# A change to a kernel

A Trainium2 kernel in raw Bass. Each change is traced through the code before it is run; then its result is given, and at the end why.

## The inputs

From the reference program:

~~~python
D_MODEL = 1024
BATCH = 1
SEQ = 512
DEPTH = 2
GRID_W = 64
CTX_LEN = 256
EPS = 1e-6
NEG = -1e30
Q_BLOCK = 128
ROPE_DIM = 64
ROPE_THETA = 10000.0
A_HEADS = 8
A_KV_HEADS = 2
A_HEAD_DIM = ROPE_DIM
A_WINDOW = 128
B_HEADS = 4
B_HEAD_DIM = ROPE_DIM
C_HEADS = 4
C_Q_RANK = 256
C_KV_RANK = 128
C_NOPE_DIM = 128
C_ROPE_DIM = ROPE_DIM
C_V_DIM = 128
D_HEADS = 8
D_HEAD_DIM = 64
D_WIN_ROWS = 8
D_WIN_COLS = 16
MIX_EVEN = A_HEADS * A_HEAD_DIM + B_HEADS * 2 * B_HEAD_DIM
MIX_ODD = C_HEADS * C_V_DIM + D_HEADS * D_HEAD_DIM
EVEN_SPLITS = (A_HEADS * A_HEAD_DIM, A_KV_HEADS * A_HEAD_DIM, A_KV_HEADS * A_HEAD_DIM, B_HEADS * 2 * B_HEAD_DIM, B_HEADS * 2 * B_HEAD_DIM, B_HEADS * 2 * B_HEAD_DIM, MIX_EVEN)
ODD_SPLITS = (C_Q_RANK, C_KV_RANK, C_ROPE_DIM, D_HEADS * D_HEAD_DIM, D_HEADS * D_HEAD_DIM, D_HEADS * D_HEAD_DIM, MIX_ODD)
IN_EVEN = sum(EVEN_SPLITS)
IN_ODD = sum(ODD_SPLITS)
HEAD_DIM = 64
LRU_WIDTH = 512
LRU_BLOCKS = 8
LRU_BLOCK = LRU_WIDTH // LRU_BLOCKS
def setup_inputs(seed=0):
    out = dict(first_inputs(seed))
    for name, value in second_inputs(seed + 1).items():
        if name != "x":
            out[name + "_2"] = value
    return out
def setup_inputs(seed=0):
    import zlib
    import numpy as np
    out = dict(_drawn_inputs(seed))
    spreads = {}
    factors = {'ev_norm_g': 6.452,
     'ev_b_ada': 2.707,
     'ev_a_sink': 8.0,
     'ev_b_lambda': 8.0,
     'ev_b_subln_g': 7.434,
     'od_norm_g': 8.0,
     'od_b_ada': 4.064,
     'od_c_q_norm_g': 8.0,
     'od_c_kv_norm_g': 8.0,
     'od_d_rpb': 8.0,
     'l0_norm_mix_2': 3.319,
     'l0_norm_ffn_2': 4.245,
     'l0_mod_b_2': 3.597,
     'l0_conv_b_2': 8.0,
     'l0_lru_ba_2': 8.0,
     'l0_lru_bx_2': 8.0,
     'l0_cmp_pe_k_2': 8.0,
     'l0_cmp_w1_k_2': 4.308,
     'l0_cmp_w2_k_2': 4.307,
     'l1_norm_mix_2': 5.349,
     'l1_norm_ffn_2': 4.345,
     'l1_mod_b_2': 5.687}
    for name, (base, spread) in spreads.items():
        noise = np.random.default_rng([zlib.crc32(name.encode()), seed]).standard_normal(out[name].shape)
        drawn = base * np.exp(spread * noise) if base else spread * noise
        out[name] = jnp.asarray(drawn.astype(out[name].dtype))
    for name, factor in factors.items():
        out[name] = (out[name] * factor).astype(out[name].dtype)
    return out
~~~

## The kernel

This version passes the check below. Parts that the changes do not touch are left out, as marked.

~~~python
from contextlib import ExitStack
import numpy as np
import concourse.bass as bass
from concourse import mybir
F32 = mybir.dt.float32
F32R = mybir.dt.float32r
ALU = mybir.AluOpType
ACT = mybir.ActivationFunctionType
AXX = mybir.AxisListType.X
NEG = -1e30
LOW = -3e38
EPS = 1e-6
# ... lines 13 to 124 left out
class Cursor:
    def __init__(self):
        self.i = 0
        self.allowed = {"ev"}
# ... lines 129 to 136 stand in the diff
                         ("l1_vw", 1, 1088), ("l1_in", 7, 2048), ("l1_out", 4, 2048), ("l1_gu", 22, 2048),
                         ("l1_wd", 12, 2048)):
        for j in EV_ORDER if name == "ev_in" else range(nch):
            plan.append((name, j, n))
    return plan
PLAN = _ring_plan()
FIRST = {}
for _i, (_name, _j, _n) in enumerate(PLAN):
    FIRST.setdefault(_name, _i)
def _is_split(i):
    return PLAN[i][0] in SPLIT or PLAN[i][0] == "ev_in" and PLAN[i][1] < 3
# ... lines 148 to 156 left out
def _ada_steps():
    loads, steps, after = [], [], {}
    i = 0
    for st, (w, c0, cds, g) in STAGES.items():
        for grp in range(6):
            for j in range(2):
                for kh in range(2):
                    loads.append((w, (c0 // 256 + grp * 2 + j) * 2 + kh))
# ... lines 165 to 171 left out
            for j in range(2):
                for kh in range(2):
                    steps.append(("chunk", st, grp, kind, cds, rows, j, kh, i))
                    i += 1
            steps.append(("sum", st, grp, kind, cds, rows, 0, 0, i))
            steps.append(("apply", st, grp, kind, cds, rows, 0, 0, i))
            after[st, grp] = len(steps)
    return loads, steps, after
# ... lines 180 to 190 left out
LOC, ALLT = ((0, 512),), ((0, 512), (512, 256))
def program(nc, A, out_d):
    ctx = ExitStack()
    with ctx:
# ... lines 195 to 217 left out
        act_value, act_exp = signal("act_value"), signal("act_exp")
        dve_value, dve_mod, dve_max, dve_probs = (
            signal(n) for n in ("dve_value", "dve_mod", "dve_max", "dve_probs"))
# ... lines 221 to 286 left out
        def Ht(k, a=0, b=768):
# ... lines 288 to 423 left out
        cq = lambda k, a, b: WK[:, 2048 + k * 512 + a:2048 + k * 512 + b]
        ckv = lambda k, a, b: WK[:, 3072 + a:3072 + b]
        sqw = lambda k, a, b: WK[:, 3840 + k * 768 + a:3840 + k * 768 + b]
        kr = lambda a, b: Bg(a, b)
        qn = lambda h, a, b: Bg(768 + h * 512 + a, 768 + h * 512 + b)
        qr = lambda j, a, b: Bg(2816 + j * 512 + a, 2816 + j * 512 + b)
# ... lines 430 to 480 left out
        def units_s():
            units = []
            for t in range(4):
                ob = 6 + t % 2
                for n in range(4):
                    nk = (n + 1) * 128
                    for br in range(3):
# ... lines 488 to 504 left out
                        units.append(dict(**heads, nk=31 if br == 0 else nk, masks=[m, m], scale=0.125, pv=pv,
                                          gate=Bg(g0, g0 + 2), valid=(br == 0 and n == 0), first=br == 0,
# ... lines 507 to 589 left out
        def tensor(pe):
# ... lines 591 to 603 left out
            def ada(n):
                for _ in range(n):
                    if cur.i == len(ADA_STEPS) or not ada_step():
                        break
# ... lines 608 to 618 left out
            def ada_apply(st, grp, kind, cds, rows):
                for n, cd in zip(rows, cds):
# ... lines 621 to 627 left out
                    else:
                        b = next_bank(event, [(act_value, ("gate", st, grp, cd))])
                        pe.matmul(bank(b), ones, a, True, True)
                    pe.then_inc(pe_product, event)
            def norm_mod(st, groups, by):
                for f in range(8):
                    for gi, tl in enumerate(groups):
                        b = next_bank(("turn", st, f, gi), by(f, gi))
                        for i, t in enumerate(tl):
# ... lines 637 to 647 left out
            def chunk_done(i):
                pe_product.at["chunk", i] = pe_product.n
            def fm_split(st, i, m, tag, t, by, segs=LOC, then=None):
                Wh, Wl = split_weights(i, 8)
                c = slice(m * 128, (m + 1) * 128)
                for gi, (s0, n) in enumerate(segs):
                    b = next_bank(("p", tag, t, s0), by(s0))
                    for k in range(8):
                        pe.wait_ge(rest_signal(i), ("rest", i, k // 4))
                        wait_h(st, k, gi)
                        hh, hl = Hh(st, k, s0, s0 + n), Hl(st, k, s0, s0 + n)
                        pe.matmul(bank(b, 0, n), Wh(k, c), hh, k == 0, False)
# ... lines 660 to 667 stand in the diff
                for t in tiles:
                    b = next_bank(("p", tag, t, 0), by(t))
                    for k in range(8):
                        pe.wait_ge(rest_signal(i), ("rest", i, k // 4))
# ... lines 672 to 677 left out
            def fm(i, ks_, m, tag, t, by, segs, src, ready, then=None):
                W = ring_view(i, ks_)
                pe.wait_ge(ring_in[i % NRING], ("ring", i))
                for gi, (s0, n) in enumerate(segs):
                    b = next_bank(("p", tag, t, s0), by(s0))
                    for k in range(ks_):
                        ready(k, gi)
# ... lines 685 to 692 stand in the diff
                for t in tiles:
                    b = next_bank(("p", tag, t, 0), by(t))
                    for k in range(ks_):
                        ready(k, 0 if t < 4 else 1)
                        pe.matmul(bank(b, 0, ncol), src(k, t * 128, (t + 1) * 128), W[:, k, c0:c0 + ncol], k == 0,
                                  k == ks_ - 1)
                    pe.then_inc(pe_product, ("p", tag, t, 0))
            def copied(tag, t, s0):
# ... lines 701 to 709 stand in the diff
                b = next_bank(("rot", tag, t), [(dve_value, ("rs", tag, t))])
                pe.matmul(bank(b), rotT, WK[:, i * 1024:i * 1024 + 512], True, True)
                pe.then_inc(pe_product, ("rot", tag, t))
            def gated(tag, t):
                return lambda s0: [(dve_value, ("e", tag, t, s0))]
            def scores(tag, u, U):
# ... lines 716 to 720 left out
                for z in range(len(U["heads"][0])):
                    for h in range(nh):
                        col, w, pairs = U["heads"][h][z]
                        at = U["sb"][h] * 512 + col
                        for j, (l, r) in enumerate(pairs):
                            if l is None and nh == 1:
                                pe.wait_ge(pool_value, ("qz", tag, u))
                                l = QZ_at(u, U["halves"][h])
                            elif l is None:
                                l, r = U["q"][h], half(r, U["halves"][h])
# ... lines 731 to 733 left out
            def turned(tag, u, U):
                pe.wait_ge(dve_probs, ("probs", tag, u))
                for gi, g in enumerate(U["groups"]):
                    b = next_bank(("flip", tag, u, gi), [(act_value, ("pt", tag, u, gi))])
                    kw = U["pv"][g[0]][2]
                    for j, i in enumerate(g):
# ... lines 740 to 744 left out
            def products(tag, u, U):
                blocks, by = U["pv"], {}
                for i, z in enumerate(blocks):
# ... lines 748 to 753 left out
                for z, i in enumerate(order):
# ... lines 755 to 793 left out
            def sum_squares(key, srcs, n, by):
                b = next_bank(("sq", key), by)
                for t in range(n // 128):
                    for k, (sq, signal_, event) in enumerate(srcs):
                        pe.wait_ge(signal_, event)
                        pe.matmul(bank(b, t, t + 1), sq[:, t * 128:(t + 1) * 128], ones[:, 0:1], k == 0,
                                  k == len(srcs) - 1)
                pe.then_inc(pe_product, ("sq", key))
            def spread(key, sq, n, by):
                pe.wait_ge(dve_value, ("diag", key))
                b = next_bank(("spread", key), by)
                pe.matmul(bank(b, 0, n), ones, sq, True, True)
                pe.then_inc(pe_product, ("spread", key))
# ... lines 807 to 910 left out
            for j in range(2):
                for m in range(2):
                    t = 2 * j + m
                    fm_split("ev", j, m, "qa", t, roped("qa", t), ALLT, rotate)
                    ada(2)
                chunk_done(j)
            fm_split("ev", 2, 0, "ka", 0, roped("ka", 0), ALLT, rotate)
            tm_split("ev", 2, 128, 128, "va", lambda t: copied("va", t, 0), range(6))
            chunk_done(2)
# ... lines 920 to 924 left out
            for q, tag in enumerate(("qb", "kb")):
                for j in range(2):
                    i = 5 + 2 * q + j
                    for m in range(2):
                        t = 2 * j + m
                        fm(i, 8, m, tag, t, roped(tag, t), ALLT, Ht, whole, rotate)
                        ada(4)
                    chunk_done(i)
            for j in range(2):
                tm(9 + j, 8, 0, 256, ("vb", j), lambda t: copied(("vb", j), t, 0), range(6), Ht, whole)
                if j == 0:
                    ada(4)
                chunk_done(9 + j)
            close(of_pe, "proj B")
            since(pe, "proj B")
            def sub_norms(i):
                for at, step in diff_steps(i):
                    t, s0, n = UNITS["B"][at]["done"]
                    sq = sq_of(at, n)
                    if step == 0:
                        sum_squares(("B", at), [(sq, act_value, ("o2", "B", at))], n, [(dve_value, ("rs", ("B", at)))])
                    else:
                        spread(("B", at), sq, n, [(dve_value, ("sub", "B", at))])
# ... lines 948 to 951 left out
            out_proj("ev_out", range(6), lambda k: None)
# ... lines 953 to 957 left out
            close(of_pe, "norm od")
            h_od = lambda k, gi: wait_h("od", k, gi)
            i = FIRST["od_in1"]
# ... lines 961 to 1012 stand in the diff
            since(pe, "proj N")
            attention("N")
            ada_until(ADA_AFTER["od", 5])
            close(of_pe, "att N")
            since(pe, "att N")
            out_proj("od_out", range(4), lambda k: None)
# ... lines 1019 to 1023 left out
            for j in range(2):
                for m in range(2):
                    t = 2 * j + m
                    fm_split("l0m", FIRST["l0_in1"] + j, m, "ag", t, gated("ag", t))
                    ada(2)
                chunk_done(FIRST["l0_in1"] + j)
            for j in range(2):
                i = FIRST["l0_in1"] + 2 + j
# ... lines 1032 to 1035 left out
                chunk_done(i)
            for j in range(2):
                i = FIRST["l0_in1"] + 4 + j
# ... lines 1039 to 1041 left out
                chunk_done(i)
# ... lines 1043 to 1045 left out
            for j in range(2):
# ... lines 1047 to 1060 left out
                chunk_done(i)
# ... lines 1062 to 1065 left out
            chunk_done(i)
# ... lines 1067 to 1158 left out
        def scalar(act):
            cur = Cursor()
            def ada(n):
                for _ in range(n):
                    if cur.i == len(ADA_STEPS) or not ada_step():
                        break
# ... lines 1165 to 1167 left out
            def ada_step():
# ... lines 1169 to 1172 left out
                if what == "apply" and kind == 2:
                    for cd in cds:
# ... lines 1175 to 1180 left out
                        act.then_inc(act_value, ("gate", st, grp, cd))
# ... lines 1182 to 1205 left out
            def copy_out(tag, t, s0, n):
                if on_act(tag, t, s0):
                    act.wait_ge(pe_product, ("p", tag, t, s0))
                    act.activation(dest(tag, t, s0, n), product(tag, t, s0, n), ACT.Copy, scale=scaled(tag))
                    act.then_inc(act_value, ("e", tag, t, s0))
            def rope(tag, t, segs):
                r = ROPES.index((tag, t))
                act.wait_ge(pe_product, ("p", tag, t, 0))
                if r > 1:
                    act.wait_ge(dve_value, ("e", *ROPES[r - 2], 0))
                    act.wait_ge(pe_product, ("rot", *ROPES[r - 2]))
                act.activation(WK[:, r % 2 * 1024:r % 2 * 1024 + 512], product(tag, t, 0, 512), ACT.Copy,
                               scale=scaled(tag))
                act.then_inc(act_value, ("raw", tag, t))
                for s0, n in segs[1:]:
                    copy_out(tag, t, s0, n)
            def tanh_gate(tag, t, segs):
                for s0, n in segs:
                    act.wait_ge(pe_product, ("p", tag, t, s0))
                    act.activation(dest(tag, t, s0, n), product(tag, t, s0, n), ACT.Tanh, scale=0.5)
                    act.then_inc(act_value, ("tanh", tag, t, s0))
# ... lines 1227 to 1313 left out
            for key in ("c", "cc", "c2"):
                act.activation(cond_th[key], vec(key, 0, 8), ACT.Tanh, scale=0.5).then_inc(act_value, ("cond", key))
# ... lines 1316 to 1357 left out
            for t in range(6):
                copy_out("va", t, 0, 128)
# ... lines 1360 to 1367 left out
            for tag in ("qb", "kb"):
                for t in range(4):
                    rope(tag, t, ALLT)
                    ada(4)
            for j in range(2):
                for t in range(6):
                    copy_out(("vb", j), t, 0, 256)
# ... lines 1375 to 1378 left out
            def diff_out(tag, u, U):
# ... lines 1380 to 1387 left out
                act.then_inc(act_value, ("o2", tag, u))
# ... lines 1389 to 1392 left out
            for t in range(6):
                norm_tile("od", t, pool_value, ("x", "ev_out", "tile", t))
# ... lines 1395 to 1398 left out
            for f in range(8):
# ... lines 1400 to 1402 left out
                act.activation(Ht(f, 0, 512), bank(where["turn", "od", f, 0]), ACT.Identity,
# ... lines 1404 to 1407 left out
            for m in range(2):
                copy_out("cq", m, 0, 512)
            for k in range(2):
                act.wait_ge(act_value if on_act("cq", k, 0) else dve_value, ("e", "cq", k, 0))
                act.activation(sqw(k, 0, 512), cq(k, 0, 512), ACT.Square).then_inc(act_value, ("o2", "cq", k))
# ... lines 1413 to 1435 stand in the diff
            close(of_act, "att M")
            since(act, "att M")
            def place_bias(h):
# ... lines 1439 to 1443 left out
            for tag, segs in (("qd", LOC), ("kd", ALLT)):
                for t in range(4):
                    for s0, n in segs:
                        copy_out(tag, t, s0, n)
# ... lines 1448 to 1450 left out
            for j in range(2):
                for t in range(6):
                    copy_out(("vd", j), t, 0, 256)
# ... lines 1454 to 1464 left out
            for t in range(4):
                norm_tile("fin1", t, pool_value, ("x", "od_out", "tile", t))
# ... lines 1467 to 1474 left out
            for t in range(4):
                if t % 2 == 0:
                    round_chunk(FIRST["l0_in1"] + t // 2)
                    round_chunk(FIRST["l0_in1"] + t // 2 + 1)
# ... lines 1479 to 1482 left out
                act.activation(tmp, product("ag", t, 0, 512), ACT.Square).then_inc(act_value, ("o2", "ag", t))
# ... lines 1484 to 1611 left out
        def vector(dve):
# ... lines 1613 to 1615 left out
            def ada(n):
                for _ in range(n):
                    if cur.i == len(ADA_STEPS) or not ada_step():
                        break
# ... lines 1620 to 1675 left out
            def norm_tile(st, t):
                dve.wait_ge(pool_value, ("rs", st, t))
                dve.tensor_scalar(WK[:, t * 1024:(t + 1) * 1024], Xt(t), rsq[:, t:t + 1], None, ALU.mult)
                dve.then_inc(dve_value, ("xn", st, t))
            def final_norm(name, t):
                gb = GB[:, 15104:16128] if name == "fin1" else H[:, 0:1024]
                dve.wait_ge(fin_in[name], name)
                dve.wait_ge(pool_value, ("rs", name, t))
# ... lines 1684 to 1708 left out
            def copy_out(tag, t, s0, n):
                if not on_act(tag, t, s0):
                    dve.wait_ge(pe_product, ("p", tag, t, s0))
                    if scaled(tag) == 1.0:
                        dve.tensor_copy(dest(tag, t, s0, n), product(tag, t, s0, n))
                    else:
                        dve.tensor_scalar(dest(tag, t, s0, n), product(tag, t, s0, n), scaled(tag), None, ALU.mult)
                    dve.then_inc(dve_value, ("e", tag, t, s0))
            def copied(tag, t, s0):
                return act_value if on_act(tag, t, s0) else dve_value
            def rope(tag, t, segs):
                d, i = dest(tag, t, 0, 512), ROPES.index((tag, t)) % 2
                dve.wait_ge(pe_product, ("rot", tag, t))
                own(dve.tensor_tensor(d, bank(where["rot", tag, t]), sinT, ALU.mult).then_inc(
                    dve_value, ("rs", tag, t)))
                dve.wait_ge(pool_value, ("rc", tag, t))
                dve.tensor_tensor(d, d, WK[:, i * 1024 + 512:i * 1024 + 1024], ALU.add).then_inc(
                    dve_value, ("e", tag, t, 0))
                for s0, n in segs[1:]:
                    copy_out(tag, t, s0, n)
            def gate(tag, t, segs):
                for s0, n in segs:
                    d = dest(tag, t, s0, n)
                    dve.wait_ge(act_value, ("tanh", tag, t, s0))
                    dve.scalar_tensor_tensor(d, d, 1.0, product(tag, t, s0, n), ALU.add, ALU.mult)
                    dve.then_inc(dve_value, ("e", tag, t, s0))
# ... lines 1735 to 1765 left out
            def weigh(tag, u, U):
# ... lines 1767 to 1776 left out
                if U["gate"] is not None:
                    dve.wait_ge(dve_probs, dve.tensor_tensor(r, r, U["gate"], ALU.mult).then_inc(dve_probs))
# ... lines 1779 to 1821 left out
            def diagonal(key, sq, n, div):
                nt = n // 128
                r = cn_r[len(cn_keys) % 2][:, 0:nt]
                if len(cn_keys) > 1:
                    own(("diag", cn_keys[-2]))
                cn_keys.append(key)
                dve.wait_ge(pe_product, ("sq", key))
                dve.tensor_scalar(r, bank(where["sq", key], 0, nt), 1.0 / div, EPS, ALU.mult, ALU.add)
                dve.then_inc(dve_value, ("rs", key))
                dve.wait_ge(pool_value, ("pow", key))
                for t in range(nt):
                    dve.tensor_scalar(sq[:, t * 128:(t + 1) * 128], ident, r[:, t:t + 1], None, ALU.mult)
                    dve.then_inc(dve_value, ("diag", key))
            def out_proj(name, st, tiles, cds, each):
                for n, t in enumerate(tiles):
                    cd = cds[0] if t < 4 else cds[1]
                    for jj in range(2):
                        i = (2 * n + jj) % 3
                        at = GATE_SLOT[st, cd] * 1024 + jj * 512
                        dve.wait_ge(act_value, ("gate", st, 4 + jj, cd))
# ... lines 1842 to 1846 left out
                        dve.then_inc(dve_value, ("gated", name, t, jj))
                    each(t)
                dve_value.at["gates done", st] = dve_value.n
            def ffn(st, gu, wd, each):
# ... lines 1851 to 1867 left out
                for hh in range(2):
# ... lines 1869 to 1873 left out
                    for t in range(4):
# ... lines 1875 to 1877 left out
                        dve.wait_ge(act_value, ("gate", st, 4 + hh, "c2"))
# ... lines 1879 to 1882 left out
                        dve.then_inc(dve_value, ("gated", wd, t, hh))
# ... lines 1884 to 1887 left out
            for key in ("c", "cc", "c2"):
                dve.wait_ge(act_value, ("cond", key))
                own(dve.scalar_tensor_tensor(cond[key], cond_th[key], 1.0, vec(key, 0, 8), ALU.add, ALU.mult).then_inc(
                    dve_value))
                dve.tensor_scalar(cond[key], cond[key], 0.5, None, ALU.mult).then_inc(dve_value, ("condition", key))
# ... lines 1893 to 1898 left out
            for t in range(6):
                dve.wait_ge(pool_value, ("rs", "ev", t))
# ... lines 1901 to 1946 left out
            for j in range(2):
# ... lines 1948 to 1952 left out
                for m in range(2):
                    rope("qa", 2 * j + m, ALLT)
                    ada(2)
            rope("ka", 0, ALLT)
            for t in range(6):
                copy_out("va", t, 0, 128)
            close(of_dve, "proj A")
            since(dve, "proj A")
            def wholes(i):
                for k in {0: (0,), 1: (7,)}.get(i, ()):
                    dve.tensor_tensor(Ht(k), Hh("ev", k, 0, 768), Hl("ev", k, 0, 768), ALU.add)
# ... lines 1964 to 1967 left out
            for tag in ("qb", "kb"):
                for t in range(4):
                    rope(tag, t, ALLT)
                    ada(4)
            for j in range(2):
                for t in range(6):
                    copy_out(("vb", j), t, 0, 256)
# ... lines 1975 to 1978 left out
            def sub_norms(i):
                for u, step in diff_steps(i):
                    t, s0, n = UNITS["B"][u]["done"]
                    o = o_of(u, n)
                    if step == 0:
                        diagonal(("B", u), sq_of(u, n), n, 128)
                    else:
                        dve.wait_ge(pe_product, ("spread", ("B", u)))
                        own(dve.scalar_tensor_tensor(o, o, gsub, bank(where["spread", ("B", u)], 0, n), ALU.mult,
# ... lines 1988 to 1994 left out
            out_proj("ev_out", "ev", range(6), ("c", "cc"), lambda t: norm_tile("od", t))
# ... lines 1996 to 1999 left out
            for f in range(8):
                mods("od", f, "cc")
                dve.wait_ge(pe_turned, ("turn", "od", f, 1))
                dve.tensor_scalar(Ht(f, 512, 768), bank(where["turn", "od", f, 1], 0, 256),
                                  scalev["od", "cc"][:, f:f + 1], shiftv["od", "cc"][:, f:f + 1], ALU.mult, ALU.add)
                dve.then_inc(dve_value, ("h", "od", f, 1))
            close(of_dve, "norm od")
# ... lines 2007 to 2042 stand in the diff
            close(of_dve, "att M")
            since(dve, "att M")
            for tag, segs in (("qd", LOC), ("kd", ALLT)):
                for t in range(4):
                    for s0, n in segs:
                        copy_out(tag, t, s0, n)
                    ada(4)
            for j in range(2):
                for t in range(6):
                    copy_out(("vd", j), t, 0, 256)
# ... lines 2053 to 2069 left out
            out_proj("od_out", "od", range(4), ("c",), twice)
# ... lines 2071 to 2074 left out
            norm_mod("l0m", LOC)
            close(of_dve, "norm l0m")
            since(dve, "norm l0m")
            i = FIRST["l0_in1"]
            for t in range(4):
# ... lines 2080 to 2083 left out
                dve.wait_ge(act_value, ("o2", "ag", t))
# ... lines 2085 to 2090 left out
            for t in range(4):
# ... lines 2092 to 2094 left out
                copy_out("ax", t, 0, 512)
# ... lines 2096 to 2262 left out
        def gpsimd(pool):
# ... lines 2264 to 2267 left out
            def ada(n):
                for _ in range(n):
                    if cur.i == len(ADA_STEPS) or not ada_step():
                        break
# ... lines 2272 to 2295 left out
            def norm_tile(st, t):
# ... lines 2297 to 2301 left out
                pool.tensor_tensor(r, r, mhalf[:, 0:1], ALU.pow).then_inc(pool_value, ("rs", st, t))
# ... lines 2303 to 2308 left out
            def rope(tag, t):
                i = ROPES.index((tag, t))
                raw, rc = WK[:, i % 2 * 1024:i % 2 * 1024 + 512], WK[:, i % 2 * 1024 + 512:i % 2 * 1024 + 1024]
                own()
                if i > 1:
                    pool.wait_ge(dve_value, ("e", *ROPES[i - 2], 0))
                pool.wait_ge(act_value, ("raw", tag, t))
                pool.tensor_tensor(rc, raw, cosT, ALU.mult).then_inc(pool_value, ("rc", tag, t))
            def power(key, i, nt):
                r = cn_r[i % 2][:, 0:nt]
                own()
                pool.wait_ge(dve_value, ("rs", key))
                pool.tensor_tensor(r, r, mhalf[:, 0:nt], ALU.pow).then_inc(pool_value, ("pow", key))
            def add(name, t, jj, n, tmp):
                x = Xt(t, jj * 512, jj * 512 + 512)
                own()
                pool.wait_ge(dve_value, ("gated", name, t, jj))
# ... lines 2326 to 2360 left out
            for j in range(2):
                rest(j + 1)
                for m in range(2):
                    rope("qa", 2 * j + m)
                    ada(2)
            rope("ka", 0)
            close(of_pool, "proj A")
            since(pool, "proj A")
            for k in range(1, 7):
                own()
                pool.tensor_tensor(Ht(k), Hh("ev", k, 0, 768), Hl("ev", k, 0, 768), ALU.add)
# ... lines 2372 to 2374 left out
            for tag in ("qb", "kb"):
                for t in range(4):
                    rope(tag, t)
# ... lines 2378 to 2381 left out
            for i, u in enumerate(B_DONE):
# ... lines 2383 to 2386 left out
            out_proj("ev_out", range(6), lambda t: norm_tile("od", t))
# ... lines 2388 to 2391 left out
            since(pool, "norm od")
            own()
            pool.memset(EXQ[:, 0:768], 0.0).then_inc(pool_value)
# ... lines 2395 to 2405 stand in the diff
            for u, U in enumerate(UNITS["M"]):
                own()
                if u > 2:
                    pool.wait_ge(pe_scores, ("scores", "M", u - 3, 0))
                hf = U["halves"][0]
# ... lines 2411 to 2440 left out
            out_proj("od_out", range(4), twice)
# ... lines 2442 to 2496 left out
        def sync(sp):
            cur = Cursor()
            ring_at = [0]
            def ada(n):
                for _ in range(n):
                    if cur.i == len(ADA_STEPS) or not ada_step():
                        break
# ... lines 2504 to 2526 left out
            def load():
                i = ring_at[0]
                ring_at[0] += 1
                if i < len(PLAN):
                    name, j, n = PLAN[i]
                    s = i % NRING
                    if i >= NRING:
                        sp.wait_ge(pe_product, ("chunk", i - NRING))
                    sp.dma_start(RING[:, s * 2048:s * 2048 + n], A[name][j]).then_inc(ring_in[s], ("ring", i), 16)
# ... lines 2536 to 2541 left out
            def ffn(st):
                for f in range(22):
                    load()
                    ada(3)
                ada_until(ADA_AFTER[st, 5])
                for cj in range(12):
                    load()
# ... lines 2549 to 2555 left out
            load()
# ... lines 2557 to 2560 left out
            load()
            sp.dma_start(CN[:, 256:NCONST], A["const"][:, 256:NCONST]).then_inc(tables_in, "tables", 16)
            for i in range(2):
                load()
            sp.wait_ge(pe_product, "early used")
            ada_load(17)
            for j in range(2):
                ada(2)
                ada(2)
                load()
            load()
            for j in range(2):
                load()
            for j in range(4):
                ada(4)
                ada(4)
                load()
            ada(4)
            for j in range(4):
                load()
            ada_until(ADA_AFTER["ev", 5])
            for j in range(4):
# ... lines 2583 to 2595 stand in the diff
                    if h < 6:
                        sp.wait_ge(pool_value, ("raw", h))
                        rpb(h)
                load()
            for j in range(2):
                load()
# ... lines 2602 to 2607 left out
            for j in range(4):
                load()
            cur.allowed |= {"l0f"}
            ada_until(ADA_AFTER["l0m", 3])
            for j in range(4):
                ada(2)
                ada(2)
                load()
            for j in range(2):
                load()
                ada(2)
            for j in range(2):
                load()
            for m in range(2):
                ada(3)
            for j in range(2 + 1 + 3 + 1):
                load()
            ada_until(ADA_AFTER["l0m", 5])
            for j in range(4):
                load()
# ... lines 2628 to 2632 left out
            for j in range(2):
                load()
            for j in range(2):
                ada(3)
                ada(3)
                load()
            for j in range(4):
                load()
            ada_until(ADA_AFTER["l1m", 5])
            for j in range(4):
                load()
# ... lines 2644 to 2672 left out
def _chunks(w, cols=256):
    k, n = w.shape
    return np.ascontiguousarray(w.reshape(k // 128, 128, n // cols, cols).transpose(2, 1, 0, 3)).reshape(
        n // cols, 128, -1)
# ... lines 2677 to 2688 left out
def _constants():
    c = np.zeros((128, NCONST), np.float32)
    p = np.arange(128)
    c[:, C_ID:C_ID + 128] = np.eye(128)
    c[:, C_ONE:C_ONE + 128] = 1.0
    s = np.arange(512)
    inv = (10000.0 ** (-np.arange(16, dtype=np.float32) / 16)).astype(np.float32)
    row, col = (s // 64).astype(np.float32), (s % 64).astype(np.float32)
    ar, ac = row[:, None] * inv, col[:, None] * inv
    ang = np.concatenate([ar, ar, ac, ac], axis=-1).astype(np.float32)
    c[:, C_COS:C_COS + 512] = np.tile(np.cos(ang).T, (2, 1))
    c[:, C_SIN:C_SIN + 512] = np.tile(np.sin(ang).T, (2, 1))
    k = np.arange(128)
    c[:, C_MA:C_MA + 128] = np.where(k[None] >= p[:, None], 0, NEG)
    c[:, C_MA + 512:C_MA + 640] = np.where(k[None] <= p[:, None], 0, NEG)
    for n in range(4):
        c[:, C_CMP + n * 31:C_CMP + n * 31 + 31] = np.where(
            np.arange(31)[None] * 16 + 31 <= (n * 128 + p)[:, None], 0, NEG)
    cols = p % 64
    cs = np.clip(cols - 8, 0, 48)
    kc = np.arange(64)
# ... lines 2710 to 2718 left out
def _layout(i):
    i = {k: np.asarray(v, np.float32) for k, v in i.items()}
    out = {}
    fm = lambda v: v.reshape(-1, 128).T
    vecs = dict(c=fm(i["c"]), cc=fm(i["c_ctx"]), c2=fm(i["c_2"]), ev_g=fm(i["ev_norm_g"]), od_g=fm(i["od_norm_g"]),
                l0m_g=fm(i["l0_norm_mix_2"]), l0f_g=fm(i["l0_norm_ffn_2"]), l1m_g=fm(i["l1_norm_mix_2"]),
                l1f_g=fm(i["l1_norm_ffn_2"]), subln=fm(i["ev_b_subln_g"]), cq_g=fm(i["od_c_q_norm_g"]),
                ckv_g=fm(i["od_c_kv_norm_g"]),
                conv_w=i["l0_conv_w_2"].reshape(4, 4, 128).transpose(2, 1, 0).reshape(128, 16),
                conv_b=fm(i["l0_conv_b_2"]), ba=fm(i["l0_lru_ba_2"]), bx=fm(i["l0_lru_bx_2"]),
                lam=fm(i["l0_lru_lambda_2"]), ev_b=fm(i["ev_b_ada"][..., :2048]),
                od_b=fm(i["od_b_ada"][..., :2048]), l0m_b=fm(i["l0_mod_b_2"][..., :2048]),
                l0f_b=fm(i["l0_mod_b_2"][..., 3072:5120]), l1m_b=fm(i["l1_mod_b_2"][..., :2048]),
                l1f_b=fm(i["l1_mod_b_2"][..., 3072:5120]))
    out["vec"] = np.concatenate([vecs[k] for k in VEC], axis=1)
# ... lines 2734 to 2739 left out
    w = i["ev_w_in"][0]
    out["ev_in"] = _chunks(w[:, np.concatenate([p4, np.arange(512, 768), 2304 + p4, np.arange(2816, 3328),
                                                np.arange(768, 2304)])])
# ... lines 2743 to 2749 stand in the diff
    h = np.arange(4)[:, None] * 256
    out["od_kvb"] = _chunks(i["od_c_w_kvb"][0][:, np.concatenate([(h + np.arange(128)).ravel(),
                                                                  (h + 128 + np.arange(128)).ravel()])], 1024)
    out["od_out"] = _chunks(i["od_w_out"][0])
# ... lines 2754 to 2757 left out
    a = np.arange(64)
    out["l0_in1"] = _chunks(w[:, np.concatenate([np.arange(0, 1024), 1536 + a, 1536 + a, 1600 + a, 1600 + a,
                                                 1664 + a, 1664 + a, 1728 + a, 1728 + a])])
    b = np.arange(128)
    in2 = _chunks(w[:, np.concatenate([1024 + p4, 1792 + b, 2048 + b, 1920 + b, 2176 + b])])
    out["l0_in2"], out["l0_in3"] = in2[:1], in2[1:]
    gt = np.array([2304 + hd * 3 + br for br in range(3) for t in range(4) for hd in (t, t + 4)])
    out["l0_gts"] = _chunks(w[:, gt], 24)
    bd = np.zeros((128, 8, 128), np.float32)
    for z, name in enumerate(("l0_lru_wa_2", "l0_lru_wx_2")):
# ... lines 2768 to 2773 left out
    out["l0_cw2"] = np.concatenate([i["l0_cmp_w2_k_2"], i["l0_cmp_w2_v_2"], i["l0_cmp_pe_k_2"].reshape(16, 128).T,
                                    i["l0_cmp_pe_v_2"].reshape(16, 128).T], axis=1)[None]
    out["l0_out"] = _chunks(i["l0_w_out_2"][np.concatenate([np.arange(512), 512 + p4])])
    w = i["l1_w_in_2"]
    out["l1_vw"] = _chunks(w[:, np.concatenate([np.arange(1152, 1280), np.arange(1856, 1864)])], 136)
    out["l1_in"] = _chunks(w[:, np.concatenate([np.arange(1024, 1152), 1792 + a, 1792 + a, np.arange(1280, 1792),
                                                p8])])
    out["l1_out"] = _chunks(i["l1_w_out_2"][p8])
# ... lines 2782 to 2800 left out
~~~

## The check

Each version is built for the chip and then run in the instruction-level simulator with its race detector on. The run must end, and the outputs must be finite and agree with the reference within bounds. A version can fail by a data race, a semaphore race, a deadlock, NaN or inf, wrong values, a read of memory that it has not written, or a refusal by the build. The simulator fills memory that was never written with NaN and refuses most reads of bytes that still belong to an earlier tile.

## Change 1, to the kernel above

~~~diff
--- before.py
+++ after.py
@@ -129,8 +129,9 @@
 EV_ORDER = (0, 1, 2, 3, 4, 7, 8, 9, 10, 11, 12, 5, 6)
 def _ring_plan():
     plan = []
-    for name, nch, n in (("ev_in", 13, 2048), ("ev_out", 4, 2048), ("od_in1", 2, 2048), ("od_qb", 1, 1536),
-                         ("od_kvb", 1, 1024), ("od_in2", 10, 2048), ("od_out", 4, 2048), ("l0_in1", 6, 2048),
+    for name, nch, n in (("ev_in", 13, 2048), ("ev_out", 4, 2048), ("od_in1", 2, 2048), ("od_gm", 1, 2048),
+                         ("od_qb", 1, 1536), ("od_kvb", 1, 1024), ("od_in2", 9, 2048), ("od_out", 4, 2048),
+                         ("l0_in1", 6, 2048),
                          ("l0_cw1", 2, 2048), ("l0_cw2", 1, 160), ("l0_in2", 1, 2048), ("l0_lru", 1, 1024),
                          ("l0_in3", 3, 2048),
                          ("l0_gts", 1, 192), ("l0_out", 4, 2048), ("l0_gu", 22, 2048), ("l0_wd", 12, 2048),
@@ -660,8 +661,8 @@
                         pe.matmul(bank(b, 0, n), Wh(k, c), hl, False, False)
                         pe.matmul(bank(b, 0, n), Wl(k, c), hh, False, k == 7)
                     pe.then_inc(pe_product, ("p", tag, t, s0))
-                    if then is not None:
-                        then(tag, t, s0)
+                if then is not None:
+                    then(tag, t)
             def tm_split(st, i, c0, ncol, tag, by, tiles=range(4)):
                 Wh, Wl = split_weights(i, 8)
                 c = slice(c0, c0 + ncol)
@@ -685,8 +686,8 @@
                         pe.matmul(bank(b, 0, n), W[:, k, m * 128:(m + 1) * 128], src(k, s0, s0 + n), k == 0,
                                   k == ks_ - 1)
                     pe.then_inc(pe_product, ("p", tag, t, s0))
-                    if then is not None:
-                        then(tag, t, s0)
+                if then is not None:
+                    then(tag, t)
             def tm(i, ks_, c0, ncol, tag, by, tiles, src, ready):
                 W = ring_view(i, ks_)
                 pe.wait_ge(ring_in[i % NRING], ("ring", i))
@@ -701,9 +702,7 @@
                 return [(act_value if on_act(tag, t, s0) else dve_value, ("e", tag, t, s0))]
             def roped(tag, t):
                 return lambda s0: [(act_value, ("raw", tag, t))] if s0 == 0 else copied(tag, t, s0)
-            def rotate(tag, t, s0):
-                if s0:
-                    return
+            def rotate(tag, t):
                 i = ROPES.index((tag, t)) % 2
                 pe.wait_ge(tables_in, "tables")
                 pe.wait_ge(act_value, ("raw", tag, t))
@@ -961,52 +960,61 @@
             for m in range(2):
                 fm(i, 8, m, "cq", m, lambda s0: copied("cq", m, s0), LOC, Ht, h_od)
             chunk_done(i)
-            sum_squares("cq", [(sqw(k, 0, 512), act_value, ("o2", "cq", k)) for k in range(2)], 512,
-                        [(dve_value, ("rs", "cq"))])
-            spread("cq", sqw(0, 0, 512), 512, [(dve_value, ("cqn", 1))])
             i += 1
             fm(i, 8, 0, "ckv", 0, lambda s0: copied("ckv", 0, s0), ALLT, Ht, h_od)
             fm(i, 8, 1, "kr", 0, roped("kr", 0), ALLT, Ht, h_od, rotate)
             chunk_done(i)
-            for z, (a0, a1) in enumerate(((0, 512), (512, 768))):
-                sum_squares(("ckv", z), [(sqw(0, a0, a1), act_value, ("o2", "ckv", z))], a1 - a0,
-                            [(dve_value, ("rs", ("ckv", z)))])
-                spread(("ckv", z), sqw(0, a0, a1), a1 - a0, [(dve_value, ("ckvn", z))])
+            halves = (("ckv", 0), 0, 512), (("ckv", 1), 512, 768)
+            sum_squares("cq", [(sqw(k, 0, 512), act_value, ("o2", "cq", k)) for k in range(2)], 512,
+                        [(dve_value, ("rs", "cq"))])
+            def gates_m(i, t0):
+                for m in range(2):
+                    fm(i, 8, m, "gm", t0 + m, gated("gm", t0 + m), LOC, Ht, h_od)
+                    if t0 + m < 7:
+                        ada(3)
+                chunk_done(i)
+            gates_m(FIRST["od_gm"], 0)
+            spread("cq", sqw(0, 0, 512), 512, [(dve_value, ("cqn", 1))])
             i = FIRST["od_qb"]
             cq_ready = lambda k, gi: pe.wait_ge(dve_value, ("cqn", k))
             ckv_ready = lambda k, gi: pe.wait_ge(dve_value, ("ckvn", gi))
+            fm(FIRST["od_in2"], 8, 0, "gm", 2, gated("gm", 2), LOC, Ht, h_od)
+            ada(3)
+            for key, a0, a1 in halves:
+                sum_squares(key, [(sqw(0, a0, a1), act_value, ("o2", *key))], a1 - a0, [(dve_value, ("rs", key))])
             for m in range(4):
                 fm(i, 2, m, "qn", m, lambda s0: copied("qn", m, s0), LOC, cq, cq_ready)
             for m in range(2):
-                fm(i, 2, 4 + m, "qr", m, roped("qr", m), LOC, cq, cq_ready, rotate)
+                fm(i, 2, 4 + m, "qr", m, roped("qr", m), LOC, cq, cq_ready)
             chunk_done(i)
+            for key, a0, a1 in halves:
+                spread(key, sqw(0, a0, a1), a1 - a0, [(dve_value, ("ckvn", int(a0 > 0)))])
+            for m in range(2):
+                rotate("qr", m)
+            fm(FIRST["od_in2"], 8, 1, "gm", 3, gated("gm", 3), LOC, Ht, h_od)
+            ada(3)
+            chunk_done(FIRST["od_in2"])
             i += 1
             for m in range(4):
                 fm(i, 1, m, "kn", m, lambda s0: copied("kn", m, s0), ALLT, ckv, ckv_ready)
             tm(i, 1, 512, 512, "vm", lambda t: copied("vm", t, 0), range(6), ckv, ckv_ready)
             chunk_done(i)
-            for j in range(4):
-                i = FIRST["od_in2"] + j
-                for m in range(2):
-                    t = 2 * j + m
-                    fm(i, 8, m, "gm", t, gated("gm", t), LOC, Ht, h_od)
-                    if t < 7:
-                        ada(3)
-                chunk_done(i)
+            for j in range(2):
+                gates_m(FIRST["od_in2"] + 1 + j, 4 + 2 * j)
             close(of_pe, "proj M")
             since(pe, "proj M")
             attention("M")
             close(of_pe, "att M")
             for q, (tag, segs) in enumerate((("qd", LOC), ("kd", ALLT))):
                 for j in range(2):
-                    i = FIRST["od_in2"] + 4 + 2 * q + j
+                    i = FIRST["od_in2"] + 3 + 2 * q + j
                     for m in range(2):
                         t = 2 * j + m
                         fm(i, 8, m, tag, t, lambda s0: copied(tag, t, s0), segs, Ht, h_od)
                         ada(4)
                     chunk_done(i)
             for j in range(2):
-                i = FIRST["od_in2"] + 8 + j
+                i = FIRST["od_in2"] + 7 + j
                 tm(i, 8, 0, 256, ("vd", j), lambda t: copied(("vd", j), t, 0), range(6), Ht, h_od)
                 chunk_done(i)
             close(of_pe, "proj N")
@@ -1413,23 +1421,29 @@
             for s0, n in ALLT:
                 copy_out("ckv", 0, s0, n)
             rope("kr", 0, ALLT)
+            def gate_m(t):
+                tanh_gate("gm", t, LOC)
+                if t < 7:
+                    ada(3)
+            for t in range(2):
+                gate_m(t)
             act.wait_ge(dve_value, ("cqn", 1))
             for z, (a0, a1) in enumerate(((0, 512), (512, 768))):
                 act.wait_ge(act_value if on_act("ckv", 0, a0) else dve_value, ("e", "ckv", 0, a0))
                 act.activation(sqw(0, a0, a1), ckv(0, a0, a1), ACT.Square).then_inc(act_value, ("o2", "ckv", z))
+            gate_m(2)
             for m in range(4):
                 copy_out("qn", m, 0, 512)
             for m in range(2):
                 rope("qr", m, LOC)
+            gate_m(3)
             for m in range(4):
                 for s0, n in ALLT:
                     copy_out("kn", m, s0, n)
             for t in range(6):
                 copy_out("vm", t, 0, 512)
-            for t in range(8):
-                tanh_gate("gm", t, LOC)
-                if t < 7:
-                    ada(3)
+            for t in range(4, 8):
+                gate_m(t)
             close(of_act, "proj M")
             since(act, "proj M")
             attention("M")
@@ -2007,36 +2021,43 @@
             since(dve, "norm od")
             for m in range(2):
                 copy_out("cq", m, 0, 512)
+            def gate_m(t):
+                gate("gm", t, LOC)
+                if t < 7:
+                    ada(3)
+            for s0, n in ALLT:
+                copy_out("ckv", 0, s0, n)
             diagonal("cq", sqw(0, 0, 512), 512, 256)
+            rope("kr", 0, ALLT)
+            for t in range(2):
+                gate_m(t)
             for k in range(2):
                 dve.wait_ge(copied("cq", k, 0), ("e", "cq", k, 0))
                 dve.wait_ge(pe_product, ("spread", "cq"))
                 dve.scalar_tensor_tensor(cq(k, 0, 512), cq(k, 0, 512), vec("cq_g", k), bank(where["spread", "cq"]),
                                          ALU.mult, ALU.mult).then_inc(dve_value, ("cqn", k))
-            for s0, n in ALLT:
-                copy_out("ckv", 0, s0, n)
-            rope("kr", 0, ALLT)
+            gate_m(2)
+            for z, (a0, a1) in enumerate(((0, 512), (512, 768))):
+                diagonal(("ckv", z), sqw(0, a0, a1), a1 - a0, 128)
+            for m in range(4):
+                copy_out("qn", m, 0, 512)
             for z, (a0, a1) in enumerate(((0, 512), (512, 768))):
                 key = ("ckv", z)
-                diagonal(key, sqw(0, a0, a1), a1 - a0, 128)
                 dve.wait_ge(copied("ckv", 0, a0), ("e", "ckv", 0, a0))
                 dve.wait_ge(pe_product, ("spread", key))
                 dve.scalar_tensor_tensor(ckv(0, a0, a1), ckv(0, a0, a1), vec("ckv_g"),
                                          bank(where["spread", key], 0, a1 - a0), ALU.mult, ALU.mult)
                 dve.then_inc(dve_value, ("ckvn", z))
-            for m in range(4):
-                copy_out("qn", m, 0, 512)
             for m in range(2):
                 rope("qr", m, LOC)
+            gate_m(3)
             for m in range(4):
                 for s0, n in ALLT:
                     copy_out("kn", m, s0, n)
             for t in range(6):
                 copy_out("vm", t, 0, 512)
-            for t in range(8):
-                gate("gm", t, LOC)
-                if t < 7:
-                    ada(3)
+            for t in range(4, 8):
+                gate_m(t)
             close(of_dve, "proj M")
             since(dve, "proj M")
             attention("M")
@@ -2395,11 +2416,13 @@
             n = len(B_DONE)
             power("cq", n, 4)
             rope("kr", 0)
+            for t in range(3):
+                ada(3)
             power(("ckv", 0), n + 1, 4)
             power(("ckv", 1), n + 2, 2)
             for m in range(2):
                 rope("qr", m)
-            for t in range(7):
+            for t in range(3, 7):
                 ada(3)
             close(of_pool, "proj M")
             since(pool, "proj M")
@@ -2583,13 +2606,11 @@
                 load()
             cur.allowed |= {"od", "l0m"}
             ada_until(ADA_AFTER["od", 3])
-            for j in range(4):
-                load()
-            for j in range(4):
-                ada(3)
-                if j < 3:
+            for loads, steps in ((2, 2), (1, 1), (1, 1), (2, 2), (1, 1), (1, 0)):
+                for j in range(loads):
+                    load()
+                for j in range(steps):
                     ada(3)
-                load()
             for j in range(4):
                 for h in (2 * j, 2 * j + 1):
                     ada(4)
@@ -2743,7 +2764,8 @@
     out["ev_out"] = _chunks(i["ev_w_out"][0][np.concatenate([p4, np.arange(512, 1024)])])
     w = i["od_w_in"][0]
     out["od_in1"] = _chunks(w[:, np.concatenate([np.arange(0, 448), np.arange(384, 448)])])
-    out["od_in2"] = _chunks(w[:, np.concatenate([np.arange(1984, 3008), np.arange(448, 1984)])])
+    out["od_gm"] = _chunks(w[:, 1984:2240])
+    out["od_in2"] = _chunks(w[:, np.concatenate([np.arange(2240, 3008), np.arange(448, 1984)])])
     h = np.arange(4)[:, None] * 192
     out["od_qb"] = _chunks(i["od_c_w_qb"][0][:, np.concatenate([(h + np.arange(128)).ravel(),
                                                                 (h + 128 + np.arange(64)).ravel()])], 768)
~~~

### Trace

1. The diff in order.
 - `_ring_plan`: new entry `od_gm` (1 chunk) before `od_qb`; `od_in2` shrinks from 10 to 9.
 - `fm_split` and `fm`: `then(tag, t)` runs after all segments; `rotate` loses `s0`.
 - PE proj M: `sum_squares`, `spread`, `gm` matmuls and `rotate("qr", m)` are reordered; `od_in2` offsets change.
 - ACT: `gate_m(0..3)` interleaved.
 - DVE: `gate_m` interleaved, ckv copies before `diagonal("cq")`, both ckv diagonals before both `ckvn`.
 - Pool: three `ada(3)` move before the ckv powers.
 - SP: loads and ada regrouped.
 - Host: `od_gm` split out of `od_in2`.

2. Host columns. `w[:, 1984:2240]` is 256 columns, one `_chunks` chunk of 8·256 = 2048 floats, matching `("od_gm", 1, 2048)`. `od_in2` is 768 + 1536 = 2304 columns, nine chunks. Gates t=0,1 are in `od_gm`, t=2..7 in in2[0..2], and q/k/v of D start at in2[3]. PE uses `FIRST["od_in2"] + 3 + 2 * q + j` = 3..6 and `+ 7 + j` = 7, 8. Gates use in2[0] for t=2,3 and `gates_m(FIRST["od_in2"] + 1 + j, 4 + 2 * j)` for 4..7. Every chunk has one consumer with the right columns.

3. Ring indices: ev_in 0..12, ev_out 13..16, od_in1 17, 18, od_gm 19, od_qb 20, od_kvb 21, od_in2 22..30. `NRING` is in left-out lines; four loads before the first `ada(2)` pair, and one load after each chunk, point to 4. Counting SP's printed loads gives 21 (0..20) before the changed loop.

4. SP by hand with four slots. (2,2): load 21 needs chunk 17, load 22 needs chunk 18, then ada for gm0, gm1. (1,1): load 23 needs chunk 19, which PE reaches after gm1's `ada(3)`; SP has already issued those two groups. Then ada for gm2. (1,1): load 24 needs chunk 20, after qb; PE by then needs only three ada groups, all issued. Then ada for gm3. (2,2): loads 25, 26 need chunks 21, 22. PE finishes chunk 22 (gm3) before 21 (kvb), so waiting on 21 first is harmless, and gm3's ada group is out. Then 27 needs 23, and 28 needs 24 after the last group. Eight loads and seven groups match the old totals. in2[0], index 22, is requested before PE could block on it for gm2. No cycle arises.

5. Chunk release. Can SP overwrite a slot early? `chunk_done(i)` records `pe_product.n`. qb is closed after qr1; its two rotations read `rotT` and WK, not the ring. in2[0] is closed only after its second half, gm3. Both are safe, since matmuls complete in program order as the Trainium skill's TensorE page states.

6. `rotate` later. For a tag with ALLT the bank order becomes p0, p512, rot instead of p0, rot, p512. Could p512 need a bank that waits on the same rot? Its `by` governs its own later release; it takes an older bank. `rotate` still waits `("raw", tag, t)`. ACT's next writer of the raw half waits `("rot", *ROPES[r - 2])`, so raw survives until read. For qr1, r-2 is kr, whose rotation is issued long before. The printed `then` passers all give `rotate`.

7. PE sequence: cq0, cq1, ckv0, ckv512, kr0, kr512, rot kr, sq cq, gm0, gm1, spread cq, gm2, sq ckv0, sq ckv1, qn0..3, qr0, qr1, spread ckv0, spread ckv1, rot qr0, rot qr1, gm3, kn. DVE consumes in this order: cq, ckv, sq cq, rot kr, kr512, gm0, gm1, spread cq, gm2, sq ckv0/1, qn, spread ckv, rot qr, gm3. The only inversion is sq cq against rot kr and kr512, a distance of two banks. A bank would have to be reused within two products to close a cycle. The body of `next_bank` is left out, but eight banks rotated, even with some ada use, leave room.

8. Cross-engine cycle. DVE at `diagonal("cq")` waits for sq cq. PE issues that after rot kr, which needs raw kr from ACT. ACT makes cq copies, squares, ckv copies and raw kr without waiting for DVE's diagonal; its r-2 wait is on older ropes. Pool does `power("cq")`, then `rope("kr", 0)`, the order in which DVE asks. ACT then does tanh gm0, gm1 and waits `("cqn", 1)`; DVE gives it after gate gm1 and spread cq, and PE's spread needs diag cq only. ACT squares ckv, then tanh gm2; PE issued gm2 ahead of the ckv sums. PE's qn waits cqn; its later spread waits diag ckv, which needs pow from Pool after its third `ada(3)`, and DVE's third group comes before those diagonals. PE, DVE and Pool keep group three ahead of the ckv sums, diagonals and powers; ACT runs it after its ckv squares and before qn. Pool's `rope("qr", m)` comes after both powers; DVE's after `ckvn`. It drains.

9. Is `sqw(0, 0, 512)` overwritten while in use? cq squares, PE sum, DVE diag after `("sq", "cq")`, PE spread, DVE `cqn` after the spread, then ACT squares ckv into it after `("cqn", 1)`. Each handover has a wait, though four more products now sit between. For ckv, DVE's diag waits for each half's own sum, and halves 0:512 and 512:768 are disjoint. `ckvn` rewrites ckv after the spread, hence after ACT's square read it.

10. `cn_r` has two slots. cq takes n%2, ckv0 the other, ckv1 cq's again. ckv1's write runs after `own(("diag", cn_keys[-2]))`, the diag of cq; Pool's power on that slot finished before it. `power` uses n, n+1, n+2, the same parity. Two diagonals back to back are therefore covered.

11. Bank releases: `spread(key, ..., ("ckvn", int(a0 > 0)))` gives 0 for a0=0 and 1 for a0=512, matching DVE's z. Event names `("o2", *key)` equal ACT's `("o2", "ckv", z)`. `roped("qr", m)` still releases on raw.

12. Moved writes: gm0..gm3 are now written while cq, ckv, sqw and qr are live. The printed ranges are WK 0:2048 (rope), 2048:3072, 3072:3840, 3840:5376, and Bg 0:3840. The place of `dest("gm", t)` is in left-out lines; nothing printed puts it on those ranges. Inside the gate, DVE waits ACT's tanh, which waits the product, and PE reuses the bank only after `("e", "gm", t, s0)`. ACT and DVE thus read the bank in turn.

13. Forecast: no fault follows from the printed lines. The riskiest new access is ACT's ckv square into `sqw(0, ...)`, closed by `act.wait_ge(dve_value, ("cqn", 1))`. The remaining risk is the unseen address of the gm gates and the ada internals. A pass is expected.

Verdict before the run: it passes the check (chance of passing: 81 in 100).

### Result

The version passed the check. It also gave the right result on a Trainium2 chip.

## Why change 1 passed

A near version deadlocked:

~~~text
DeadlockException: Deadlock detected!
simulate(): machine quiescent with 14 timeline(s) still parked — deadlock:
  Core 0: DVE waits for SP, SP waits for PE, PE waits for DVE.
  Core 0: DVE is stuck at I-14726 (TensorScalarPtr, kernel.py:85): bias_in0 (Sem137) is 32 and must be >= 48. SP I-19873 (DMACopy, kernel.py:123) would add 16, but comes 1 instruction after I-19871, where SP is stuck; 4 more instructions would add to it.
  Core 0: SP is stuck at I-19871 (DMACopy, kernel.py:123): pe_product (Sem100) is 133 and must be >= 142. PE I-2544 (Matmult, kernel.py:61) would add 1, but PE is stuck at it; 353 more instructions would add to it.
[cut]
~~~

From that version to this one:

~~~diff
--- before.py
+++ after.py
@@ -2607,11 +2607,9 @@
             cur.allowed |= {"od", "l0m"}
             ada_until(ADA_AFTER["od", 3])
-            for j in range(4):
-                load()
-            for j in range(4):
-                ada(3)
-                if j < 3:
+            for loads, steps in ((2, 2), (1, 1), (1, 1), (2, 2), (1, 1), (1, 0)):
+                for j in range(loads):
+                    load()
+                for j in range(steps):
                     ada(3)
-                load()
             for j in range(4):
                 for h in (2 * j, 2 * j + 1):
~~~

SP is the place where this could most easily break: it issues both the ring loads and the ada loads, in one order. In the plan after the change, index 19 is `od_gm` and index 20 is `od_qb`. PE closes chunk 20 only after gm2 and the `ada(3)` call that follows it.

`load()` waits for `("chunk", i - NRING)`. With four slots (NRING is left out, but the loads suggest four), load 24 waits for chunk 20. The near version issued loads 21 to 24 first and its `ada(3)` calls after them, so load 24 stood in front of the ada loads that chunk 20 needs.

Its message shows that cycle: DVE needs `bias_in0` at 48 and has 32, the next DMA for it comes after SP's stuck I-19871, SP needs `pe_product` at 142, the count at which chunk 20 closes, and has 133, and PE waits for DVE. That I-19871 is load 24 is likely; the message does not name it.

`((2, 2), (1, 1), (1, 1), (2, 2), (1, 1), (1, 0))` issues three groups before load 24, and keeps enough issued before each later load. In the kernel before the change the old order was safe: chunks 17 to 20 were od_in1, qb and kvb, closed before any `gm` gate.

The rule comes from the code and the message. The chip was run for the passing version; the near version was not run there.

The trace in hindsight. The forecast was right. Step 4 decided it: its load and group counts recount correctly, and the near version's deadlock is the cycle it ruled out.

Step 7 is false at "The only inversion is sq cq against rot kr and kr512": its own lists also swap rot kr and kr512. Step 9 is false at "four more products now sit between": ada aside, five (ckv0, ckv512, kr0, kr512, rot kr) now come before the cq sum and two (gm0, gm1) between sum and spread. Step 13 calls ACT's ckv square into `sqw(0, ...)` a new access, but the diff shows that square and its wait on `("cqn", 1)` as unchanged lines.

Steps 3 (NRING), 6 (ROPES order), 7 (`next_bank`), 8 (ada internals) and 12 (address of gm) rested on left-out lines. The simulator pass settles these doubts for the check, and the chip gave the right result.

To carry over. When a ring chunk is moved earlier and its consumer also runs steps fed by the same issuing queue, check each load's wait: every feed that the awaited chunk's closing needs must be issued before that load.
